# A change to a kernel

A Trainium2 kernel in Tile. Each change is traced through the code before it is run; then its result is given, and at the end why.

## The inputs

From the reference program:

~~~python
D_MODEL = 1024
BATCH = 1
SEQ = 512
DEPTH = 2
CTX_LEN = 256
GRID_W = 64
EPS = 1e-6
ROPE_BASE = 10000.0
Q_BLOCK = 128
f32 = jnp.float32
H_A = 4
DH_A = 64
DV_A = 2 * DH_A
A_W = H_A * DV_A
H_B = 4
DH_B = 128
B_W = H_B * DH_B
GDN_CHUNK = 64
CONV_K = 5
H_C = 8
DH_C = 128
WIN_R = 8
WIN_C = 16
MIX_ODD = H_C * DH_C
MIX_EVEN = A_W + B_W
EVEN_IN = 3 * A_W + 4 * B_W + 4 * H_B
EVEN_CUTS = [A_W, 2 * A_W, 3 * A_W, 3 * A_W + 3 * B_W, 3 * A_W + 4 * B_W]
FF_HIDDEN = ((8 * D_MODEL // 3 + 255) // 256) * 256
N_EVEN = (DEPTH + 1) // 2
N_ODD = DEPTH // 2
kernel_name = "hybrid_diffattn_gdn_natten_trunk"
_drawn_inputs = setup_inputs
def setup_inputs(seed: int = 0) -> dict:
    key = jax.random.key(seed)
    ks = jax.random.split(key, 24)
    d = D_MODEL
    nrm = lambda k, shape, s: jax.random.normal(k, shape, f32) * s
    dt = jnp.exp(jax.random.uniform(ks[17], (N_EVEN, 2, H_B), f32, math.log(1e-3), math.log(1e-1)))
    return {
        "x": nrm(ks[0], (BATCH, SEQ, d), 1.0),
        "c": nrm(ks[1], (BATCH, d), 1.0),
        "ctx": nrm(ks[2], (BATCH, CTX_LEN, d), 1.0),
        "c_ctx": nrm(ks[3], (d,), 1.0),
        "ada_w": nrm(ks[4], (DEPTH, d, 6 * d), 0.5 * d ** -0.5),
        "ada_b": nrm(ks[5], (DEPTH, 6 * d), 0.01),
        "norm_mix": 1.0 + nrm(ks[6], (DEPTH, d), 0.02),
        "norm_ffn": 1.0 + nrm(ks[7], (DEPTH, d), 0.02),
        "ffn_w_in": nrm(ks[8], (DEPTH, d, 2 * FF_HIDDEN), d ** -0.5),
        "ffn_w_out": nrm(ks[9], (DEPTH, FF_HIDDEN, d), FF_HIDDEN ** -0.5),
        "even_w_in": nrm(ks[10], (N_EVEN, d, EVEN_IN), d ** -0.5),
        "even_w_out": nrm(ks[11], (N_EVEN, MIX_EVEN, d), MIX_EVEN ** -0.5),
        "diff_qk_gain": 1.0 + nrm(ks[12], (N_EVEN, 2, DH_A), 0.02),
        "diff_lambda": nrm(ks[13], (N_EVEN, 4, DH_A), 0.1),
        "diff_subln": 1.0 + nrm(ks[14], (N_EVEN, DV_A), 0.02),
        "gdn_conv": nrm(ks[15], (N_EVEN, CONV_K, 3 * B_W), CONV_K ** -0.5),
        "gdn_a_log": jnp.log(jax.random.uniform(ks[16], (N_EVEN, 2, H_B), f32, 1.0, 16.0)),
        "gdn_dt_bias": dt + jnp.log(-jnp.expm1(-dt)),
        "gdn_norm": 1.0 + nrm(ks[18], (N_EVEN, DH_B), 0.02),
        "odd_w_in": nrm(ks[19], (N_ODD, d, 3 * MIX_ODD), d ** -0.5),
        "odd_w_out": nrm(ks[20], (N_ODD, MIX_ODD, d), MIX_ODD ** -0.5),
        "na_qk_gain": 1.0 + nrm(ks[21], (N_ODD, 2, DH_C), 0.02),
        "na_rpb": nrm(ks[22], (N_ODD, H_C, 2 * WIN_R - 1, 2 * WIN_C - 1), 0.02),
    }
def setup_inputs(seed=0):
    import zlib
    import numpy as np
    out = dict(_drawn_inputs(seed))
    spreads = {}
    factors = {'ada_b': 3.51,
     'norm_mix': 8.0,
     'norm_ffn': 6.656,
     'diff_qk_gain': 8.0,
     'diff_lambda': 8.0,
     'diff_subln': 58.067,
     'gdn_norm': 8.0,
     'na_qk_gain': 8.0,
     'na_rpb': 200.0}
    for name, (base, spread) in spreads.items():
        noise = np.random.default_rng([zlib.crc32(name.encode()), seed]).standard_normal(out[name].shape)
        drawn = base * np.exp(spread * noise) if base else spread * noise
        out[name] = __import__('jax').numpy.asarray(drawn.astype(out[name].dtype))
    for name, factor in factors.items():
        out[name] = (out[name] * factor).astype(out[name].dtype)
    return out
~~~

## The kernel

This version passes the check below. Parts that the changes do not touch are left out, as marked.

~~~python
import math
from contextlib import ExitStack
import concourse.bass as bass
import concourse.tile as tile
from concourse import mybir
F32 = mybir.dt.float32
F32R = mybir.dt.float32r
I32 = mybir.dt.int32
AF = mybir.ActivationFunctionType
ALU = mybir.AluOpType
AX = mybir.AxisListType
PSUM = bass.MemoryType.PSUM
D = 1024
NC_TOK = 256
NL_TOK = 512
NT = NC_TOK + NL_TOK
KT = 8
EPS = 1e-6
# ... lines 19 to 21 left out
LAT = slice(256, 768)
# ... lines 23 to 26 left out
def const_layout():
# ... lines 28 to 30 left out
    def add(name, a):
        a = np.ascontiguousarray(a, np.float32).reshape(128, -1)
        o = sum(x.shape[1] for x in parts)
        CONST_W[name] = (o, a.shape[1])
        parts.append(a)
# ... lines 36 to 50 left out
    col = (t % 64).astype(np.float32)
# ... lines 52 to 54 left out
    return np.concatenate(parts, axis=1)
# ... lines 56 to 58 left out
LAB = [""]
def lab(name):
    LAB[0] = name
    MARK(name)
# ... lines 63 to 70 left out
        self.done = set()
    def add(self, gen, prio, name=None, after=(), cls=0):
        self.s.append([gen, prio, self.t, name, set(after), name or "", cls])
# ... lines 74 to 97 left out
def build(tc, a, out, dbg=None):
    nc = tc.nc
    V, G, S, T, DMA = nc.vector, nc.gpsimd, nc.scalar, nc.tensor, nc.sync
    es = ExitStack()
    with es:
        cp = es.enter_context(tc.tile_pool(name="cp", bufs=1))
        hp = es.enter_context(tc.tile_pool(name="hp", bufs=1))
        wp = es.enter_context(tc.tile_pool(name="wp", bufs=4))
# ... lines 106 to 108 left out
        DMA.dma_start(out=cst, in_=a["cst"])
        def cc(name):
            o, n = CONST_W[name]
            return cst[:, o:o + n]
        ident, ones = cc("ident"), cc("le")[:, 127:128]
# ... lines 114 to 121 left out
            st = wp.tile([128, n], F32, name="st", tag="st", bufs=2)
# ... lines 123 to 127 left out
            hi = wp.tile([128, n], F32R, name="whi", tag="whi", bufs=3)
# ... lines 129 to 134 left out
        def mm3(ps, pairs, pace=0):
# ... lines 136 to 147 left out
        def rsqrt(pool, v, n, tag="rs"):
            y = pool.tile([128, n], F32, name="rs_y", tag=tag + "y")
            t = pool.tile([128, n], F32, name="rs_t", tag=tag + "t")
            vh = pool.tile([128, n], F32, name="rs_v", tag=tag + "v")
            V.tensor_scalar(out=y.bitcast(I32), in0=v.bitcast(I32), scalar1=1, scalar2=None, op0=ALU.logical_shift_right)
            V.tensor_scalar(out=y.bitcast(I32), in0=y.bitcast(I32), scalar1=-1.0, scalar2=float(0x5F375A86), op0=ALU.mult, op1=ALU.add)
            V.tensor_scalar(out=vh, in0=v, scalar1=-0.5, scalar2=None, op0=ALU.mult)
            for _ in range(3):
                V.tensor_tensor(out=t, in0=y, in1=y, op=ALU.mult)
                V.tensor_tensor(out=t, in0=t, in1=vh, op=ALU.mult)
                V.scalar_tensor_tensor(out=y, in0=t, scalar=1.5, in1=y, op0=ALU.add, op1=ALU.mult)
            return y
        scT = ct("scT", [128, KT, 32])
        V.memset(scT, 0.0)
        S.activation(out=scT[:, :, 0:2], in_=cvec, func=AF.Silu)
# ... lines 163 to 211 left out
        def norm_mod(x, av, sv, pool, psp, mk, lat_only=False, perm=False):
# ... lines 213 to 217 left out
            for k in range(KT):
                sq = ssq if k == 0 else pool.tile([128, NT], F32, name="sq", tag="sq", bufs=2)
# ... lines 220 to 226 left out
            t0 = tts[0]
# ... lines 228 to 238 left out
            for k in range(KT):
                t = pool.tile([128, NT], F32, name="nt", tag="nt", bufs=2)
                for s, sl in segs:
# ... lines 242 to 248 left out
                    V.scalar_tensor_tensor(
                        out=lo[k][:, sl], in0=t[:, sl], scalar=sv[s][:, k:k + 1], in1=hi[k][:, sl].bitcast(F32),
                        op0=ALU.add, op1=ALU.subtract,
                    )
            return hi, lo
        env = dict(locals())
        import types
        kx = types.SimpleNamespace(**env)
        dr = es.enter_context(tc.tile_pool(name="dr", bufs=1, space=bass.MemoryType.DRAM))
        kx.mixd = [dr.tile([128, NT], F32, name=f"mixd{i}", tag=f"mixd{i}") for i in range(4)]
        kx.mixa = [dr.tile([128, NT], F32, name=f"mixa{i}", tag=f"mixa{i}") for i in range(4)]
        kx.qkvd = [[dr.tile([128, 772], F32, name=f"qkvd{i}{z}", tag=f"qkvd{i}{z}") for z in range(3)] for i in range(4)]
        kx.x1d = [dr.tile([128, NT], F32, name=f"x1d{c}", tag=f"x1d{c}") for c in range(KT)]
        kx.rawd = [dr.tile([128, 6, 256], F32, name=f"rawd{i}", tag=f"rawd{i}") for i in range(6)]
        kx.sgd = [dr.tile([128, NT], F32, name=f"sgd{i}", tag=f"sgd{i}") for i in range(4)]
        with tc.tile_pool(name="x0", bufs=1) as x0p, tc.tile_pool(name="x0s", bufs=2, space=PSUM) as x0s:
            x = []
            for k in range(KT):
                t = x0p.tile([128, NT], F32, name=f"x0_{k}", tag=f"x0_{k}")
                DMA.dma_start(out=t, in_=a["xT"][:, k, :])
                x.append(t)
            def stage0(src, n):
                st = x0p.tile([128, n], F32, name="st0", tag="st0", bufs=12)
                if src is not None:
                    DMA.dma_start(out=st, in_=src)
# ... lines 274 to 278 left out
        if dbg == "h0":
            for k in range(KT):
                t = cp.tile([128, 512], F32, name="dbg", tag="dbg")
                V.tensor_tensor(out=t, in0=hi[k][:, LAT].bitcast(F32), in1=lo[k][:, LAT].bitcast(F32), op=ALU.add)
                DMA.dma_start(out=out[:, k, :], in_=t)
            return
        x = l0_mixer(kx, hi, lo, es)
        if dbg == "x1":
            for k in range(KT):
                DMA.dma_start(out=out[:, k, :], in_=x[k][:, LAT])
            return
        if dbg == "c1":
            for k in range(KT):
                DMA.dma_start(out=out[:, k, 0:256], in_=x[k][:, CTX])
                DMA.dma_start(out=out[:, k, 256:512], in_=x[k][:, CTX])
            return
        ffn(kx, x, 0, False)
        if dbg == "x2":
            for k in range(KT):
                DMA.dma_start(out=out[:, k, :], in_=x[k][:, LAT])
            return
        l1_mixer(kx, x)
        if dbg == "x3":
            for k in range(KT):
                DMA.dma_start(out=out[:, k, :], in_=x[k][:, LAT])
            return
        ffn(kx, x, 1, True)
        for k in range(KT):
            DMA.dma_start(out=out[:, k, :], in_=x[k][:, LAT])
def tok_off(c):
    return 128 * c if c < 2 else 260 + 128 * (c - 2)
def l0_mixer(kx, hi, lo, xes):
    tc, nc, a = kx.tc, kx.nc, kx.a
    V, G, S, T, DMA = nc.vector, nc.gpsimd, nc.scalar, nc.tensor, nc.sync
    DR = nc.sync
    cc, ident, ones, wsplit, mm3, rsqrt, scal = kx.cc, kx.ident, kx.ones, kx.wsplit, kx.mm3, kx.rsqrt, kx.scal
    es, es2, es3 = ExitStack(), ExitStack(), ExitStack()
    with es:
        dn = es.enter_context(tc.tile_pool(name="dn", bufs=1))
        dp = es.enter_context(tc.tile_pool(name="dp", bufs=2, space=PSUM))
        mp = es2.enter_context(tc.tile_pool(name="mp", bufs=1))
        ma = es3.enter_context(tc.tile_pool(name="ma", bufs=1, side="right"))
# ... lines 321 to 324 left out
        def mt(name, shape, bufs=1, dt=F32, tag=None):
            return mp.tile(shape, dt, name=name, tag=tag or name, bufs=bufs)
        def at(name, shape, bufs=1, dt=F32, tag=None):
            return ma.tile(shape, dt, name=name, tag=tag or name, bufs=bufs)
        def dps(n):
            return dp.tile([128, n], F32, name="d", tag="d")
# ... lines 331 to 334 left out
        def load(name, shape):
            t = mt(name, shape)
            DMA.dma_start(out=t, in_=a[name])
            return t
        lab("setup")
        convw = load("convw", [128, 12, 5])
        alog = load("alog", [128, 8])
        dtb = load("dtb", [128, 8])
        gdnn = load("gdnn", [128, 1])
        MB2 = mt("MB2", [112, 16, 16])
        Z = mt("Z", [112, 16, 16])
        V.memset(MB2, 0.0)
        V.memset(Z, 0.0)
        V.memset(Z.rearrange("p a b -> p (a b)")[:, 0:256:17], 1.0)
        zrow = mt("kin", [128, 772])[:, 0:768].rearrange("p (a b) -> p a b", b=128)
        V.memset(zrow, 0.0)
        xd = {}
        for d in range(2):
            for w in range(2):
                xd[d, w] = drp.tile([6 * CS], F32, name=f"xd{d}{w}", tag=f"xd{d}{w}")
# ... lines 355 to 360 stand in the diff
            wk = []
            for k0, k1 in ((0, 3), (3, 6), (6, 8)) if i == 0 else ((0, 4), (4, 8)):
                wh, wl = wsplit(a[f"w0v{i}"][:, k0 * n:k1 * n], (k1 - k0) * n)
                wk += [(wh[:, j * n:j * n + n], wl[:, j * n:j * n + n]) for j in range(k1 - k0)]
            for tt in range(6):
# ... lines 366 to 376 stand in the diff
            for sl in (CTX, LAT):
                ps = dps(sl.stop - sl.start)
                mm3(ps, [
                    (wh[:, k * 128:k * 128 + 128], wl[:, k * 128:k * 128 + 128], hi[k][:, sl], lo[k][:, sl])
# ... lines 381 to 384 left out
        def gates():
            lab("gates")
            n48 = [128, 6, 8]
            beta = mt("beta", n48)
            nbeta = mt("nbeta", n48)
# ... lines 390 to 393 left out
            ea = mt("ea", [128, 8])
            S.activation(out=ea, in_=alog, func=AF.Exp)
            gtmp = mt("kin", [128, 772])
            z, e, w, u = (gtmp[:, 48 * i:48 * i + 48].rearrange("p (t g) -> p t g", g=8) for i in range(4))
            V.tensor_tensor(out=z, in0=gts[:, :, 8:16], in1=dtb.unsqueeze(1).to_broadcast(n48), op=ALU.add)
# ... lines 399 to 411 left out
            la = mt("la", n48)
            V.scalar_tensor_tensor(
                out=la, in0=z, scalar=-1.0, in1=ea.unsqueeze(1).to_broadcast(n48), op0=ALU.mult, op1=ALU.mult
# ... lines 415 to 417 left out
            for d, (inc, exc) in enumerate((("le", "gt"), ("ge", "lt"))):
                r = la[:, :, 4 * d:4 * d + 4]
                T.matmul(out=gp[:, 0, :, 4 * d:4 * d + 4], lhsT=cc(inc), rhs=r, start=True, stop=True)
                T.matmul(out=gp[:, 1, :, 4 * d:4 * d + 4], lhsT=cc(exc), rhs=r, start=True, stop=True)
            T.matmul(out=gp[:, 2], lhsT=ones.to_broadcast([128, 128]), rhs=la, start=True, stop=True)
            ge = mt("gexp", [128, 3, 6, 8])
            S.activation(out=ge, in_=gp, func=AF.Exp)
            neg = mt("neg", n48)
            V.tensor_scalar(out=neg, in0=ge[:, 0], scalar1=-1.0, scalar2=None, op0=ALU.mult)
            gt_.update(beta=beta, nbeta=nbeta, la=la, eg=ge[:, 0], kgs=ge[:, 1], egl=ge[:, 2], neg=neg)
            yield 1100, 0
        def conv_unit(tix, src, dst):
            cin = dn.tile([128, 776], F32, name="cin", tag="cin", bufs=1)
            for o, n in ((0, 2), (258, 4), (774, 2)):
                V.memset(cin[:, o:o + n], 0.0)
            def ev(ps, sl):
                o = sl.start + (2 if sl.start == 0 else 6)
                S.activation(out=cin[:, o:o + ps.shape[1]], in_=ps, func=AF.Copy)
            yield from fm_unit(src, ev)
            cv = dn.tile([128, 772], F32, name="cv", tag="xc", bufs=1)
# ... lines 438 to 444 left out
        def transposes(src_of, dst_evict, gap=700, psf=pps):
            for hf in range(2):
                ps = psf([128, 3, 128])
                for i in range(3):
                    T.transpose(out=ps[:, i, :], in_=src_of(3 * hf + i), identity=ident)
                dst_evict(ps, hf)
                yield 330, (0 if hf == 0 else gap)
        def b_dense(h):
            lab(f"Bd{h}")
# ... lines 454 to 456 left out
        def b_pre(h):
            lab(f"Bp{h}")
            kr = mt("kin", [128, 772])
            DMA.dma_start(out=kr, in_=kx.qkvd[h][0])
            qT = mt("qT", [128, 772], bufs=2)
            DMA.dma_start(out=qT, in_=kx.qkvd[h][1])
            ss = mt("ss", [128, 12])
            ktok = mt("ktok", [128, 6, 128], bufs=2)
            def ev_k(ps, hf):
                S.activation(out=ktok[:, 3 * hf:3 * hf + 3, :], in_=ps, func=AF.Copy)
                for i in range(3):
                    c = 3 * hf + i
                    S.activation(out=ps[:, i, :], in_=ps[:, i, :], func=AF.Square, accum_out=ss[:, c:c + 1])
            def ev_q(ps, hf):
                for i in range(3):
                    c = 6 + 3 * hf + i
                    S.activation(out=ps[:, i, :], in_=ps[:, i, :], func=AF.Square, accum_out=ss[:, c:c + 1])
            yield from transposes(lambda c: kr[:, tok_off(c):tok_off(c) + 128], ev_k, 0, qps)
            yield from transposes(lambda c: qT[:, tok_off(c):tok_off(c) + 128], ev_q, 0, qps)
            V.tensor_scalar(out=ss, in0=ss, scalar1=EPS, scalar2=None, op0=ALU.add)
            r = rsqrt(mp, ss, 12, tag="l2")
            rq = mt("rq", [128, 6], bufs=2)
            V.tensor_scalar(out=rq, in0=r[:, 6:12], scalar1=128.0 ** -0.5, scalar2=None, op0=ALU.mult)
            G.tensor_tensor(out=ktok, in0=ktok, in1=r[:, 0:6].unsqueeze(2).to_broadcast([128, 6, 128]), op=ALU.mult)
            vr = mt("kin", [128, 772])
            DMA.dma_start(out=vr, in_=kx.qkvd[h][2])
            vtok = mt("vtok", [128, 6, 128], bufs=2)
            yield from transposes(
                lambda c: vr[:, tok_off(c):tok_off(c) + 128],
                lambda ps, hf: S.activation(out=vtok[:, 3 * hf:3 * hf + 3, :], in_=ps, func=AF.Copy), 5000, qps,
            )
            kT = mt("kT", [128, 6, 128])
            yield from transposes(
                lambda c: ktok[:, c, :],
                lambda ps, hf: S.activation(out=kT[:, 3 * hf:3 * hf + 3, :], in_=ps, func=AF.Copy), 700, qps,
            )
            lab(f"Bg{h}")
            decs = []
            for d in range(2):
                inc, exc = (("le", "gt"), ("ge", "lt"))[d]
                Lm = mt("kin", [128, 772])[:, 0:768].rearrange("p (a b) -> p a b", b=128)
                G.tensor_tensor(
                    out=Lm, in0=cc(exc).unsqueeze(1).to_broadcast([128, 6, 128]),
                    in1=gt_["la"][:, :, 4 * d + h:4 * d + h + 1].to_broadcast([128, 6, 128]), op=ALU.mult,
                )
                dec = mt("dec", [128, 6, 128], bufs=4)
                for hf in range(2):
                    ps = qps([128, 3, 128])
                    for i in range(3):
                        T.matmul(out=ps[:, i, :], lhsT=Lm[:, 3 * hf + i, :], rhs=cc(inc), start=True, stop=True)
                    S.activation(out=dec[:, 3 * hf:3 * hf + 3, :], in_=ps, func=AF.Exp)
                    yield 650, 0
                G.tensor_tensor(out=dec, in0=dec, in1=cc(inc).unsqueeze(1).to_broadcast([128, 6, 128]), op=ALU.mult)
                decs.append(dec)
            MB = mt("MB", [112, 256])
            aqs = [mt("aq", [128, 6, 128], bufs=4) for d in range(2)]
            for hf in range(2):
                h3 = slice(3 * hf, 3 * hf + 3)
                ps = qps([128, 3, 128])
                for i in range(3):
                    c = 3 * hf + i
                    T.matmul(out=ps[:, i, :], lhsT=kT[:, c, :], rhs=qT[:, tok_off(c):tok_off(c) + 128], start=True, stop=True)
                for d in range(2):
# ... lines 520 to 522 left out
                for i in range(3):
                    c = 3 * hf + i
                    T.matmul(out=ps[:, i, :], lhsT=kT[:, c, :], rhs=kT[:, c, :], start=True, stop=True)
                for d in range(2):
                    for i in range(3):
                        c = 3 * hf + i
                        V.scalar_tensor_tensor(
                            out=decs[d][:, c, :], in0=ps[:, i, :], scalar=gt_["nbeta"][:, c, 4 * d + h:4 * d + h + 1],
# ... lines 531 to 533 left out
            for d in range(2):
                md = drp.tile([6 * CS], F32, name="md", tag="md", bufs=2)
                DR.dma_start(out=full_ap(md), in_=decs[d])
                DR.dma_start(out=MB2[64:112] if d else MB[0:48, :].rearrange("p (j i) -> p j i", i=16), in_=diag_ap(md))
            NMs = decs
            yield 0, 8000
            lab(f"Bs{h}")
            V.tensor_copy(out=MB2[0:48], in_=MB[0:48].rearrange("p (j i) -> p i j", i=16))
            prod = mt("MB", [112, 256])
            for i in range(1, 16):
                pv = prod[:, 0:i * i].rearrange("p (c j) -> p c j", j=i)
                V.tensor_tensor(
                    out=pv, in0=MB2[:, i, 0:i].unsqueeze(1).to_broadcast([112, i, i]),
                    in1=Z[:, 0:i, 0:i].rearrange("p j c -> p c j"), op=ALU.mult,
                )
                V.tensor_reduce(out=Z[:, i, 0:i], in_=pv, op=ALU.add, axis=AX.X)
            ZT = mt("MB", [112, 16, 16])
            V.tensor_copy(out=ZT, in_=Z.rearrange("p a b -> p b a"))
            for d in range(2):
                for w in range(2):
                    src = Z if w == d else ZT
                    DR.dma_start(out=diag_ap(xd[d, w]), in_=src[64 * d:64 * d + 48])
            bst[h] = dict(qT=qT, rq=rq, ktok=ktok, kT=kT, vtok=vtok, aq=aqs, NM=NMs, X=[], Xt=[])
            yield 0, 10000
        def b_load(h):
            lab(f"Bl{h}")
            for d in range(2):
                X = mt("X", [128, 6, 128], bufs=2)
                Xt = mt("Xt", [128, 6, 128], bufs=4)
                DR.dma_start(out=X, in_=full_ap(xd[d, 0]))
                DR.dma_start(out=Xt, in_=full_ap(xd[d, 1]))
                bst[h]["X"].append(X)
                bst[h]["Xt"].append(Xt)
            yield 0, 4000
        def b_inv(h, d):
            lab(f"Bi{h}{d}")
            st = bst[h]
            X, Xt, NM = st["X"][d], st["Xt"][d], st["NM"][d]
            for b in (16, 32, 64):
                msk = cc(("yf" if d == 0 else "yb") + str(b))
                xsel = X.rearrange("p c (P two b) -> p (c P) two b", two=2, b=b)[:, :, d, :]
# ... lines 575 to 578 left out
                Y = mt("Y", [128, 6, 64], bufs=2)
                V.tensor_tensor(out=Y, in0=yp, in1=msk.unsqueeze(1).to_broadcast([128, 6, 64]), op=ALU.mult)
                yield 1300, 900
                if b == 64:
                    rows = slice(64 * d, 64 * d + 64)
                    for hf in range(2):
                        ps = pps([128, 3, 128])
                        for i in range(3):
                            T.matmul(out=ps[rows, i, :], lhsT=Y[:, 3 * hf + i, :], rhs=Xt[:, 3 * hf + i, :], start=True, stop=True)
                        xh = Xt[rows, 3 * hf:3 * hf + 3, :]
                        V.tensor_tensor(out=xh, in0=ps[rows], in1=xh, op=ALU.add)
                        yield 650, (0 if hf == 0 else 900)
# ... lines 591 to 596 left out
                yield from transposes(
                    lambda c: X[:, c, :],
                    lambda ps, hf: S.activation(out=Xt[:, 3 * hf:3 * hf + 3, :], in_=ps, func=AF.Copy), 900,
# ... lines 600 to 602 left out
        def b_scan(h, d):
            lab(f"Bsc{h}{d}")
            st = bst[h]
            if h not in oaccs:
                oaccs[h] = mt("oacc", [128, 6, 128], bufs=2)
                seens[h] = set()
            oacc, seen = oaccs[h], seens[h]
            qT, ktok, vtok = st["qT"], st["ktok"], st["vtok"]
            Xt, aq = st["Xt"][d], st["aq"][d]
            order = ([0, 1, 2, 3, 4, 5], [1, 0, 5, 4, 3, 2])[d]
            col = 4 * d + h
            Wt = st["NM"][d]
            for hf in range(2):
                h3 = slice(3 * hf, 3 * hf + 3)
                kn = mt("Y", [128, 6, 64], bufs=2).rearrange("p a b -> p (a b)").rearrange("p (a b) -> p a b", b=128)
                V.tensor_tensor(out=kn, in0=ktok[:, h3, :], in1=gt_["neg"][:, h3, col:col + 1].to_broadcast([128, 3, 128]), op=ALU.mult)
                ps = pps([128, 3, 128])
                for i in range(3):
                    T.matmul(out=ps[:, i, :], lhsT=kn[:, i, :], rhs=Xt[:, 3 * hf + i, :], start=True, stop=True)
                S.activation(out=Wt[:, h3, :], in_=ps, func=AF.Copy)
                yield 650, (0 if hf == 0 else 700)
            def accum(c, ps, scale=None):
# ... lines 625 to 630 left out
                else:
                    if scale is None:
                        V.tensor_copy(out=o, in_=ps)
                    else:
                        S.activation(out=o, in_=ps, func=AF.Copy, scale=scale)
                    seen.add(c)
            s0 = None
            for stp, c in enumerate(order):
                u = mt("u", [128, 128], bufs=2)
                up = pps([128, 2, 128])
                T.matmul(out=up[:, 0, :], lhsT=Xt[:, c, :], rhs=vtok[:, c, :], start=True, stop=s0 is None)
                if s0 is not None:
                    T.matmul(out=up[:, 0, :], lhsT=Wt[:, c, :], rhs=s0, start=False, stop=True)
                    T.matmul(out=up[:, 1, :], lhsT=qT[:, tok_off(c):tok_off(c) + 128], rhs=s0, start=True, stop=True)
                S.activation(out=u, in_=up[:, 0, :], func=AF.Copy, scale=gt_["beta"][:, c, col:col + 1])
                if s0 is not None:
                    accum(c, up[:, 1, :], gt_["eg"][:, c, col:col + 1])
                if stp < 5:
                    kg = mt("kg", [128, 128], bufs=2)
                    G.tensor_scalar(out=kg, in0=ktok[:, c, :], scalar1=gt_["kgs"][:, c, col:col + 1], scalar2=None, op0=ALU.mult)
                yield 650, 700
                so = pps([128, 2, 128])
                if stp < 5:
                    T.matmul(out=so[:, 0, :], lhsT=kg, rhs=u, start=True, stop=True)
                T.matmul(out=so[:, 1, :], lhsT=aq[:, c, :], rhs=u, start=True, stop=True)
                if stp < 5:
                    s1 = mt(f"s{d}", [128, 128], bufs=2)
                    if s0 is None:
                        V.tensor_copy(out=s1, in_=so[:, 0, :])
                    else:
                        V.scalar_tensor_tensor(
                            out=s1, in0=s0, scalar=gt_["egl"][:, c, col:col + 1], in1=so[:, 0, :], op0=ALU.mult, op1=ALU.add
# ... lines 663 to 666 left out
        def b_post(h):
            lab(f"postb{h}")
            yield from post(oaccs[h], bst[h]["rq"], gdnn, h, "b")
        def post(o, rq, gain, kt, tag):
            ss = mt("pss" + tag, [128, 6])
            junk = mt("u", [128, 128], bufs=2)
            for c in range(6):
                S.activation(out=junk, in_=o[:, c, :], func=AF.Square, accum_out=ss[:, c:c + 1])
            v = mt("pv" + tag, [128, 6])
            if rq is not None:
                V.tensor_tensor(out=ss, in0=ss, in1=rq, op=ALU.mult)
                V.tensor_tensor(out=ss, in0=ss, in1=rq, op=ALU.mult)
            V.tensor_scalar(out=v, in0=ss, scalar1=1.0 / 128.0, scalar2=EPS, op0=ALU.mult, op1=ALU.add)
            r = rsqrt(mp, v, 6, tag="po" + tag)
            if rq is not None:
                V.tensor_tensor(out=r, in0=r, in1=rq, op=ALU.mult)
            G.tensor_tensor(out=o, in0=o, in1=r.unsqueeze(2).to_broadcast([128, 6, 128]), op=ALU.mult)
            yield 0, 6000
            yield from transposes(
                lambda c: o[:, c, :],
                lambda ps, hf: S.activation(out=o[:, 3 * hf:3 * hf + 3, :], in_=ps, func=AF.Copy, scale=gain),
            )
            if kt == 3:
                last.append(o)
            else:
                S.dma_start(out=kx.mixd[kt], in_=o.rearrange("p c i -> p (c i)"))
        def a_dense(h):
            lab(f"Ad{h}")
            ws = [wsplit(a["w0qk"][h, half], 1024) for half in range(2)]
            for tt in range(6):
                ps = dps(256)
                mm3(ps, [
                    (hi[k][:, tt * 128:tt * 128 + 128], lo[k][:, tt * 128:tt * 128 + 128],
# ... lines 700 to 709 stand in the diff
            def ev(ps, sl):
                S.activation(out=sg[:, sl], in_=ps, func=AF.Silu)
            yield from fm_unit(a["w0g"][h], ev)
            S.dma_start(out=kx.sgd[h], in_=sg)
        def sps(shape):
            return sp.tile(shape, F32, name="t", tag="t")
        lab("setupA")
        again = at("again", [128, 2, 64])
        DMA.dma_start(out=again, in_=a["again"])
        dlam = at("dlam", [128, 4, 64], tag="e", bufs=2)
# ... lines 720 to 727 stand in the diff
        dl = dlam.rearrange("p (u w) f -> p u w f", w=2)
        V.tensor_tensor(out=lamt, in0=dl[:, :, 0, :], in1=dl[:, :, 1, :], op=ALU.mult)
        V.tensor_reduce(out=lam2, in_=lamt, op=ALU.add, axis=AX.X)
        S.activation(out=lam2, in_=lam2, func=AF.Exp)
        V.tensor_tensor(out=nlam, in0=lam2[:, 1:2], in1=lam2[:, 0:1], op=ALU.subtract)
        V.tensor_scalar(out=nlam, in0=nlam, scalar1=-LAM_INIT, scalar2=None, op0=ALU.add)
        subs = at("subs", [128, 1])
        V.tensor_scalar(out=subs, in0=subl, scalar1=1.0 - LAM_INIT, scalar2=None, op0=ALU.mult)
        def etile():
            return at("e", [128, NT], bufs=2)
        def a_attn(h):
            lab(f"Ap{h}")
            vo = 128 * (h % 2)
            vt = at("av", [128, 6, 128])
# ... lines 742 to 776 stand in the diff
            class U:
                pass
            def score(u, m):
                if m == 0:
                    u.E, u.acc = [], at("aac", [128, 2], bufs=2)
                    u.nm = at("anm", [128, 2], bufs=2)
                E = etile()
                u.E.append(E)
                n = 128 * u.nk
                ps = sp.tile([128, 1024], F32, name="S", tag="S")
                o = 0
                for sl in u.segs:
                    w = sl.stop - sl.start
                    T.matmul(out=ps[:, o:o + w], lhsT=qTt[64 * m:64 * m + 64, u.tt, :], rhs=kf[64 * m:64 * m + 64, sl], start=True, stop=True)
                    o += w
                nm = u.nm[:, m:m + 1]
                V.tensor_reduce(out=nm, in_=ps[:, 0:n], op=ALU.max, axis=AX.X)
                V.tensor_scalar(out=nm, in0=nm, scalar1=-0.125, scalar2=None, op0=ALU.mult)
                S.activation(out=E[:, 0:n], in_=ps[:, 0:n], func=AF.Exp, scale=0.125, bias=nm, accum_out=u.acc[:, m:m + 1])
                return (1300 if u.lat else 430), 1500
            def comb(u):
                u.r12 = at("ar12", [128, 2], bufs=2)
                cf = at("acf", [128, 1], bufs=2)
                V.reciprocal(out=u.r12, in_=u.acc)
                V.scalar_tensor_tensor(out=cf, in0=u.acc[:, 0:1], scalar=nlam, in1=u.r12[:, 1:2], op0=ALU.mult, op1=ALU.mult)
# ... lines 802 to 804 left out
            def fin(u):
                PT = at("PT", [128, 6, 128])
                for k0 in range(0, u.nk, 3):
                    n = min(3, u.nk - k0)
                    ps = sps([128, 3, 128])
                    for i in range(n):
                        T.transpose(out=ps[:, i, :], in_=u.E[1][:, 128 * (k0 + i):128 * (k0 + i) + 128], identity=ident)
                    S.activation(out=PT[:, k0:k0 + n, :], in_=ps[:, 0:n, :], func=AF.Copy)
                    yield 330, 300
                ov = sps([128, 128])
                for i in range(u.nk):
                    T.matmul(out=ov, lhsT=PT[:, i, :], rhs=vt[:, u.kts[i], :], start=(i == 0), stop=(i == u.nk - 1))
                S.activation(out=osb[:, u.tt, :], in_=ov, func=AF.Copy, scale=u.r12[:, 0:1])
                yield 215 * u.nk, 0
            prev = None
            for tt in (2, 3, 4, 5, 0, 1):
                u = U()
                u.tt, u.lat = tt, tt >= 2
# ... lines 823 to 826 left out
                if prev:
                    yield from fin(prev)
# ... lines 829 to 831 left out
            yield from fin(prev)
            lab(f"posta{h}")
            ss = at("pss", [128, 6])
            junk = etile()[:, 0:128]
            for c in range(6):
                S.activation(out=junk, in_=osb[:, c, :], func=AF.Square, accum_out=ss[:, c:c + 1])
            V.tensor_scalar(out=ss, in0=ss, scalar1=1.0 / 128.0, scalar2=EPS, op0=ALU.mult, op1=ALU.add)
            r = rsqrt(ma, ss, 6, tag="apo")
            G.tensor_tensor(out=osb, in0=osb, in1=r.unsqueeze(2).to_broadcast([128, 6, 128]), op=ALU.mult)
            mo = at("PT", [128, 6, 128])
            yield 0, 4000
            for hf in range(2):
                ps = sps([128, 3, 128])
                for i in range(3):
                    T.transpose(out=ps[:, i, :], in_=osb[:, 3 * hf + i, :], identity=ident)
                S.activation(out=mo[:, 3 * hf:3 * hf + 3, :], in_=ps, func=AF.Copy, scale=subs)
# ... lines 848 to 850 left out
        DENSE = 3
        def adas():
            for l, b in ((0, 1), (0, 2)):
                yield from kx.ada_gen(l, b, psp=dp, mk="d", gap=0, kg=1)
        ada_it = adas()
        def filled(gen, n):
            for y in gen:
                yield y
                keep = LAB[0]
                for _ in range(n):
                    next(ada_it, None)
                lab(keep)
        hi2, lo2 = {}, {}
        def split(k, m):
            hi2[k] = kx.hp.tile([128, NT], F32R, name=f"hhi{k}", tag=f"hhi{k}")
            lo2[k] = kx.hp.tile([128, NT], F32R, name=f"hlo{k}", tag=f"hlo{k}")
            S.activation(out=hi2[k], in_=m, func=AF.Copy)
            V.tensor_tensor(out=lo2[k], in0=m, in1=hi2[k].bitcast(F32), op=ALU.subtract)
        def mix_in(k, src, gate=None):
            m = kx.wstage(None, 1024)[:, 0:NT]
            DMA.dma_start(out=m, in_=src)
            if gate is not None:
                g = kx.wstage(None, 1024)[:, 0:NT]
                DMA.dma_start(out=g, in_=gate)
                G.tensor_tensor(out=m, in0=m, in1=g, op=ALU.mult)
            split(k, m)
        def out_part(xc, c, wh, wl, wo, kts):
            for s, sl in ((1, CTX), (0, LAT)):
                ps = dps(sl.stop - sl.start)
# ... lines 880 to 886 left out
        def out1():
            lab("out1")
            for k in range(6):
                if k < 3:
                    mix_in(k, kx.mixa[k])
                else:
                    mix_in(k, kx.mixd[k - 3], kx.sgd[k - 3])
            for c in range(KT):
                xc = dn.tile([128, 776], F32, name="xc", tag=("cin", "xc")[c % 2])[:, 0:NT]
                DMA.dma_start(out=xc, in_=a["xT"][:, c, :])
                wh, wl = wsplit(a["w0outa"][c], 768)
# ... lines 898 to 911 stand in the diff
            w.add(b_load(h), 0, f"load{h}", {f"pre{h}"} | ({f"inv{h - 1}0", f"inv{h - 1}1"} if h else set()), 0)
            for d in range(2):
# ... lines 914 to 920 stand in the diff
        es3.close()
        xp = xes.enter_context(tc.tile_pool(name="xp", bufs=1, side="right"))
        x = [xp.tile([128, NT], F32, name=f"x{k}", tag=f"x{k}") for k in range(KT)]
        lab("out2")
        mix_in(6, kx.mixa[3])
        g = kx.wstage(None, 1024)[:, 0:NT]
        DMA.dma_start(out=g, in_=kx.sgd[3])
        m = last[0].rearrange("p c i -> p (c i)")
        V.tensor_tensor(out=m, in0=m, in1=g, op=ALU.mult)
        split(7, m)
        for z in range(2):
            wh, wl = wsplit(a["w0outb"][z], 1024)
            for c in range(4 * z, 4 * z + 4):
                DMA.dma_start(out=x[c], in_=kx.x1d[c])
                out_part(x[c], c, wh, wl, 256 * (c % 4), [6, 7])
# ... lines 936 to 941 stand in the diff
    return bass.AP(f.tensor, f.offset, [[128, 128], [CS, 6], [1, 128]])
def diag_ap(t):
    f = t[:]
    return bass.AP(f.tensor, f.offset, [[16 * 128 + 16, 48], [128, 16], [1, 16]])
def ffn(kx, x, l, lat_only):
    tc, nc, a = kx.tc, kx.nc, kx.a
    V, G, S, T, DMA = nc.vector, nc.gpsimd, nc.scalar, nc.tensor, nc.sync
    scal = kx.scal
    segs = [(0, LAT)] if lat_only else [(1, CTX), (0, LAT)]
    with tc.tile_pool(name="fp", bufs=2) as fp, tc.tile_pool(name="fs", bufs=2, space=PSUM) as fs:
# ... lines 952 to 954 left out
        def astage(src, n):
            st = fp.tile([128, n], F32, name="ast", tag="ast", bufs=2)
            DMA.dma_start(out=st, in_=src)
            return st
        def adas():
            for b in range(3):
                yield from kx.ada_gen(1, b, fs, "ax", stage=astage, kg=KT)
# ... lines 962 to 964 left out
        for gi, (t0, ng) in enumerate(GROUPS):
            mids = []
            for t in range(t0, t0 + ng):
                ws = []
                for z in range(2):
                    ada_step()
                    lab(f"ffi{l}{gi}")
                    ws.append(kx.wsplit(a["wfi"][l, t, z], 1024))
                mh = fp.tile([128, NT], F32R, name="mh", tag="mh", bufs=8)
                ml = fp.tile([128, NT], F32R, name="ml", tag="ml", bufs=8)
                for s, sl in segs:
                    n = sl.stop - sl.start
                    pss = []
                    for z in range(2):
# ... lines 979 to 984 left out
                        pss.append(ps)
# ... lines 986 to 988 left out
                    S.activation(out=mh[:, sl], in_=sg, func=AF.Copy)
                    V.tensor_tensor(out=ml[:, sl], in0=sg, in1=mh[:, sl].bitcast(F32), op=ALU.subtract)
                mids.append((mh, ml))
            for c in range(KT):
                ada_step()
                lab(f"ffo{l}{gi}")
# ... lines 995 to 1006 left out
def l1_mixer(kx, x):
    tc, nc, a = kx.tc, kx.nc, kx.a
    V, G, S, T, DMA = nc.vector, nc.gpsimd, nc.scalar, nc.tensor, nc.sync
    scal, ident, mm3, wsplit = kx.scal, kx.ident, kx.mm3, kx.wsplit
    with tc.tile_pool(name="l1n", bufs=1) as np_, tc.tile_pool(name="l1ns", bufs=2, space=PSUM) as nps:
# ... lines 1012 to 1014 left out
    with tc.tile_pool(name="l1", bufs=2) as lp, tc.tile_pool(name="l1d", bufs=3, space=PSUM) as dp, \
            tc.tile_pool(name="l1s", bufs=2, space=PSUM) as sp, tc.tile_pool(name="l1m", bufs=3, space=PSUM) as pp:
        nag = lp.tile([128, 2], F32, name="nag", tag="nag", bufs=1)
        DMA.dma_start(out=nag, in_=a["nag"])
# ... lines 1019 to 1029 left out
        def head(h, qraw):
            hp2 = h % 2
            lab(f"L{h}d")
            raw = lp.tile([128, 10, 128], F32, name="raw", tag="raw", bufs=1)
# ... lines 1034 to 1044 left out
            sq = lp.tile([128, 10, 128], F32, name="sq", tag="sq", bufs=1)
            S.activation(out=sq[:, 0:6, :], in_=raw[:, 0:6, :], func=AF.Square)
            S.activation(out=sq[:, 6:10, :], in_=qraw[:, :, 128 * hp2:128 * hp2 + 128], func=AF.Square)
            ss = lp.tile([128, 10], F32, name="ss", tag="ss", bufs=1)
# ... lines 1049 to 1116 left out
        for c in range(KT):
# ... lines 1118 to 1122 left out
            xv = x[c][:, LAT].rearrange("p (r c) -> p r c", r=8)
# ... lines 1124 to 1161 left out
    for gi, (t0, ng) in enumerate(GROUPS):
# ... lines 1163 to 1209 left out
~~~

## The check

Each version is built for the chip and then run in the instruction-level simulator with its race detector on. The run must end, and the outputs must be finite and agree with the reference within bounds. A version can fail by a data race, a semaphore race, a deadlock, NaN or inf, wrong values, a read of memory that it has not written, or a refusal by the build. The simulator fills memory that was never written with NaN and refuses most reads of bytes that still belong to an earlier tile. Tile gives a tile its slot at its first write; tiles of one tag take their slots in the order in which the code first writes them, while other ready work may be reordered; a deadlock over slots is found when the kernel is built.

## Change 1, to the kernel above

~~~diff
--- before.py
+++ after.py
@@ -355,6 +355,16 @@
                 DR.dma_start(out=full_ap(xd[d, w]), in_=zrow)
         gts = mt("gts", [128, 6, 16])
         gt_ = {}
+        def rawt():
+            return dn.tile([128, 2, 256], F32, name="ar", tag="ar", bufs=2)
+        later = []
+        def aged(gen):
+            for y in gen:
+                yield y
+                for it in later:
+                    it[0] -= 1
+                while later and later[0][0] <= 0:
+                    later.pop(0)[1]()
         def vpair(i):
             lab("vpair")
             n = 272 if i == 0 else 256
@@ -366,11 +376,13 @@
                 ts = slice(tt * 128, tt * 128 + 128)
                 ps = dps(n)
                 mm3(ps, [(hi[k][:, ts], lo[k][:, ts], wk[k][0], wk[k][1]) for k in range(KT)])
-                ar = dn.tile([128, 256], F32, name="ar", tag="ar", bufs=2)
-                S.activation(out=ar, in_=ps[:, 0:256], func=AF.Copy)
+                if tt % 2 == 0:
+                    ar = rawt()
+                S.activation(out=ar[:, tt % 2, :], in_=ps[:, 0:256], func=AF.Copy)
                 if i == 0:
                     V.tensor_copy(out=gts[:, tt, :], in_=ps[:, 256:272])
-                S.dma_start(out=kx.rawd[4 + i][:, tt, :], in_=ar)
+                if tt % 2:
+                    S.dma_start(out=kx.rawd[4 + i][:, tt - 1:tt + 1, :], in_=ar)
                 yield 2600, 0
         def fm_unit(src, evict):
             wh, wl = wsplit(src, 1024)
@@ -700,10 +712,57 @@
                      ws[k // 4][0][:, (k % 4) * 256:(k % 4) * 256 + 256], ws[k // 4][1][:, (k % 4) * 256:(k % 4) * 256 + 256])
                     for k in range(KT)
                 ])
-                ar = dn.tile([128, 256], F32, name="ar", tag="ar", bufs=2)
-                S.activation(out=ar, in_=ps, func=AF.Copy)
-                S.dma_start(out=kx.rawd[h][:, tt, :], in_=ar)
+                if tt % 2 == 0:
+                    ar = rawt()
+                S.activation(out=ar[:, tt % 2, :], in_=ps, func=AF.Copy)
+                if tt % 2:
+                    a_prep(h, tt - 1, ar)
                 yield 2600, 0
+        def scratch():
+            return dn.tile([128, 776], F32, name="scr", tag="cin", bufs=1)[:, 0:NT]
+        def a_prep(h, t0, ar):
+            lab(f"Ap{h}")
+            ss = at("ass", [128, 8])
+            sq = scratch()[:, 0:512]
+            S.activation(out=sq, in_=ar.rearrange("p t i -> p (t i)"), func=AF.Square)
+            V.tensor_reduce(out=ss, in_=sq.rearrange("p (g f) -> p g f", f=64), op=ALU.add, axis=AX.X)
+            V.tensor_scalar(out=ss, in0=ss, scalar1=1.0 / 64.0, scalar2=EPS, op0=ALU.mult, op1=ALU.add)
+            r = rsqrt(ma, ss, 8, tag="ar")
+            rg = ar.rearrange("p t (g f) -> p (t g) f", f=64)
+            G.tensor_tensor(out=rg, in0=rg, in1=r.unsqueeze(2).to_broadcast([128, 8, 64]), op=ALU.mult)
+            for z in range(2):
+                av = ar[:, :, 128 * z:128 * z + 128].rearrange("p t (m f) -> p t m f", f=64)
+                G.tensor_tensor(out=av, in0=av, in1=again[:, z, :].unsqueeze(1).unsqueeze(1).to_broadcast([128, 2, 2, 64]), op=ALU.mult)
+            if t0 >= 2:
+                xv = ar.rearrange("p t (g f two) -> p t g f two", g=4, two=2)
+                x0, x1 = xv[:, :, :, :, 0], xv[:, :, :, :, 1]
+                cosv, sinv = (
+                    cc(n).rearrange("p (t f) -> p t f", f=32)[:, t0 - 2:t0, :].unsqueeze(2).to_broadcast([128, 2, 4, 32])
+                    for n in ("cos", "sin")
+                )
+                tmp = scratch()[:, 0:512].rearrange("p (i t g f) -> p i t g f", i=2, t=2, g=4)
+                ta, tb = tmp[:, 0], tmp[:, 1]
+                V.tensor_tensor(out=ta, in0=x0, in1=sinv, op=ALU.mult)
+                G.tensor_tensor(out=tb, in0=x1, in1=sinv, op=ALU.mult)
+                V.tensor_tensor(out=x0, in0=x0, in1=cosv, op=ALU.mult)
+                G.tensor_tensor(out=x1, in0=x1, in1=cosv, op=ALU.mult)
+                V.tensor_tensor(out=x0, in0=x0, in1=tb, op=ALU.subtract)
+                V.tensor_tensor(out=x1, in0=x1, in1=ta, op=ALU.add)
+            def fin():
+                keep = LAB[0]
+                lab(f"Ap{h}")
+                for z in range(2):
+                    ps = dps(256).rearrange("p (t i) -> p t i", i=128)
+                    av = ar[:, :, 128 * z:128 * z + 128]
+                    for i in range(2):
+                        T.transpose(out=ps[:, i, :], in_=av[:, i, :], identity=ident)
+                    S.activation(out=av, in_=ps, func=AF.Copy)
+                S.dma_start(out=kx.rawd[h][:, t0:t0 + 2, :], in_=ar)
+                if t0 == 4:
+                    w.done.add(f"Ap{h}")
+                lab(keep)
+            later.append([DEFER, fin])
+            lab(f"Ad{h}")
         def g_unit(h):
             lab(f"G{h}")
             sg = dn.tile([128, 776], F32, name="cin", tag="cin", bufs=1)[:, 0:NT]
@@ -720,8 +779,6 @@
         DMA.dma_start(out=dlam, in_=a["dlam"])
         subl = at("subl", [128, 1])
         DMA.dma_start(out=subl, in_=a["subl"])
-        cosv = cc("cos").rearrange("p (t f) -> p t f", f=32).unsqueeze(2).to_broadcast([128, 4, 2, 32])
-        sinv = cc("sin").rearrange("p (t f) -> p t f", f=32).unsqueeze(2).to_broadcast([128, 4, 2, 32])
         lamt = at("lamt", [128, 2, 64], tag="e", bufs=2)
         lam2 = at("lam2", [128, 2])
         nlam = at("nlam", [128, 1])
@@ -742,35 +799,9 @@
             DMA.dma_start(out=vt, in_=kx.rawd[4 + h // 2][:, :, vo:vo + 128])
             qTt = at("aqT", [128, 6, 128])
             kTt = at("akT", [128, 6, 128])
-            for z, dst in ((1, kTt), (0, qTt)):
-                zs = slice(128 * z, 128 * z + 128)
-                raw = at("araw", [128, 6, 128])
-                DMA.dma_start(out=raw, in_=kx.rawd[h][:, :, zs])
-                ss = at("ass", [128, 12])
-                sq = etile()
-                S.activation(out=sq.rearrange("p (t i) -> p t i", i=128), in_=raw, func=AF.Square)
-                V.tensor_reduce(out=ss, in_=sq.rearrange("p (g f) -> p g f", f=64), op=ALU.add, axis=AX.X)
-                V.tensor_scalar(out=ss, in0=ss, scalar1=1.0 / 64.0, scalar2=EPS, op0=ALU.mult, op1=ALU.add)
-                r = rsqrt(ma, ss, 12, tag="ar")
-                r12 = raw.rearrange("p t (m f) -> p (t m) f", m=2)
-                G.tensor_tensor(out=r12, in0=r12, in1=r.unsqueeze(2).to_broadcast([128, 12, 64]), op=ALU.mult)
-                G.tensor_tensor(out=r12, in0=r12, in1=again[:, z, :].unsqueeze(1).to_broadcast([128, 12, 64]), op=ALU.mult)
-                xv = raw[:, 2:6, :].rearrange("p t (m f two) -> p t m f two", m=2, two=2)
-                x0, x1 = xv[:, :, :, :, 0], xv[:, :, :, :, 1]
-                ta, tb = (etile()[:, 0:512].rearrange("p (i t m f) -> p i t m f", i=2, t=4, m=2) for _ in range(2))
-                V.tensor_tensor(out=ta[:, 0], in0=x0, in1=cosv, op=ALU.mult)
-                G.tensor_tensor(out=ta[:, 1], in0=x1, in1=sinv, op=ALU.mult)
-                V.tensor_tensor(out=tb[:, 0], in0=x0, in1=sinv, op=ALU.mult)
-                G.tensor_tensor(out=tb[:, 1], in0=x1, in1=cosv, op=ALU.mult)
-                V.tensor_tensor(out=x0, in0=ta[:, 0], in1=ta[:, 1], op=ALU.subtract)
-                V.tensor_tensor(out=x1, in0=tb[:, 0], in1=tb[:, 1], op=ALU.add)
-                yield 0, 8000
-                for hf in range(2):
-                    ps = sps([128, 3, 128])
-                    for i in range(3):
-                        T.transpose(out=ps[:, i, :], in_=raw[:, 3 * hf + i, :], identity=ident)
-                    S.activation(out=dst[:, 3 * hf:3 * hf + 3, :], in_=ps, func=AF.Copy)
-                    yield 330, 200
+            DMA.dma_start(out=kTt, in_=kx.rawd[h][:, :, 128:256])
+            DMA.dma_start(out=qTt, in_=kx.rawd[h][:, :, 0:128])
+            yield 0, 3000
             lab(f"Aa{h}")
             kf = kTt.rearrange("p t i -> p (t i)")
             osb = at("osb", [128, 6, 128])
@@ -898,14 +929,14 @@
                 out_part(xc, c, wh, wl, 0, range(6))
                 DMA.dma_start(out=kx.x1d[c], in_=xc)
                 yield 6000, 0
-        w.add(vpair(0), 0, "vp0", (), DENSE)
+        w.add(aged(vpair(0)), 0, "vp0", (), DENSE)
         w.add(gates(), 0, "gates", ("vp0",), 1)
         units = [("Bd0", b_dense(0), ("vp0",)), ("Ad0", a_dense(0), ()), ("Bd1", b_dense(1), ()), ("Bd2", b_dense(2), ()),
                  ("Ad1", a_dense(1), ()), ("vp1", vpair(1), ()), ("Bd3", b_dense(3), ()), ("Ad2", a_dense(2), ()),
                  ("Ad3", a_dense(3), ()), ("G0", filled(g_unit(0), 4), ()), ("G1", filled(g_unit(1), 4), ()), ("G2", filled(g_unit(2), 4), ()),
                  ("G3", filled(g_unit(3), 4), ()), ("out1", filled(out1(), 2), ("att2", "post2"))]
         for i, (nm, gen, deps) in enumerate(units):
-            w.add(gen, 10 + i, nm, deps, DENSE)
+            w.add(aged(gen), 10 + i, nm, deps, DENSE)
         w.add(ada_it, 30, "ada", ("out1",), DENSE)
         for h in range(4):
             w.add(b_pre(h), 1, f"pre{h}", {f"Bd{h}", "gates"} | ({f"pre{h - 1}"} if h else set()), 1)
@@ -914,7 +945,7 @@
                 w.add(b_inv(h, d), 3, f"inv{h}{d}", {f"load{h}"}, 0)
                 w.add(b_scan(h, d), 2, f"scan{h}{d}", {f"inv{h}{d}"}, 0)
             w.add(b_post(h), 4, f"post{h}", {f"scan{h}0", f"scan{h}1"}, 0)
-            deps = {f"Ad{h}"} | ({"vp1"} if h == 2 else set()) | ({f"att{h - 1}"} if h else set())
+            deps = {f"Ap{h}"} | ({"vp1"} if h == 2 else set()) | ({f"att{h - 1}"} if h else set())
             w.add(a_attn(h), 5, f"att{h}", deps, 2)
         w.run()
         tc.cur_priority = w.pc[DENSE]
@@ -936,6 +967,7 @@
         es2.close()
         w.close()
     return x
+DEFER = 6
 CS = 8 * (16 * 128 + 16)
 def full_ap(t):
     f = t[:]
~~~

### Trace

1. The diff, hunk by hunk.
 - Hunk 1 adds `rawt()`: pool `dn`, tag `ar`, `bufs=2`, shape [128, 2, 256] (2 KiB per partition). It also adds the list `later` and the wrapper `aged`.
 - Hunk 2, `vpair`: one `ar` tile per two token tiles, and one store of `rawd[4 + i][:, tt - 1:tt + 1, :]`.
 - Hunk 3, `a_dense`: the same pairing, then `a_prep(h, tt - 1, ar)`. New are `scratch()` (tag `cin`, one buffer), `ass` [128, 8], `rsqrt` of width 8 and the deferred `fin`, which uses `dps(256)` (PSUM tag `d`, two buffers).
 - Hunk 4 removes the `cosv`, `sinv` views of width [128, 4, 2, 32].
 - Hunk 5, `a_attn`: the prep block goes, and two loads into `kTt` and `qTt` replace it.
 - Hunk 6: dense units are wrapped in `aged`. `att` depends on `Ap{h}` in place of `Ad{h}`.
 - Hunk 7: `DEFER = 6`.

2. `vpair` pairing. At tt=0 a tile X is taken and half 0 is written; at tt=1 half 1 is written and `rawd[4 + i][:, 0:2, :]` is stored. At tt=2 and 3 tile Y goes to rows 2:4, and at tt=4 and 5 the next tile goes to rows 4:6. X's last access is the store at tt=1, traced before the third tile's first write at tt=4, so the two slots rotate. Both halves are written before the store by `S.activation(out=ar[:, tt % 2, :], ...)`. This hunk closes on that line.

3. Indices and operands of `a_prep`. `sq` is [128, 512], viewed as 8 groups of 64, which matches `ass` [128, 8] and the [128, 8, 64] broadcast. The groups per token tile are q0, q1, k0, k1, so `128 * z` selects the right pair for `again[:, z, :]`. For t0=2 the cosine slice is 0:2, for t0=4 it is 2:4, and t0=0 (context) skips rotation. Rotation: `ta` = x0·sin and `tb` = x1·sin are both formed before x0 and x1 are overwritten; the results are x0·cos − tb and x1·cos + ta, the same as in the removed block. The GpSimd operands are all SBUF (`ar`, `r`, `again`, constants, scratch), and the Trainium skill's GPSIMD reference bars that engine only from PSUM. `again` is loaded in the setup, before `w.run()`. No fault here.

4. Layout after `fin`. Each [128 tokens, 128 channels] block is transposed and copied back over `av`, so `rawd[h][:, t, 0:128]` becomes channels by tokens. `kTt` takes columns 128:256 and `qTt` 0:128, the form that `score` reads. `Ap{h}` is added to `w.done` only when t0 == 4, after all three stores are traced, if callbacks run in list order. `while later and later[0][0] <= 0` pops from the front, so they do.

5. Does the deferral fit two `ar` slots? Take Ad0 on entry with `later` empty (vp0 and Bd0 append nothing), and name its tiles A (tt 0, 1), B (tt 2, 3), C (tt 4, 5). `aged` decrements after each resumed yield.
 - tt=0: A half 0 written.
 - tt=1: A half 1, `a_prep` appends [6, finA]; yield, A=5.
 - tt=2: B half 0; yield, A=4.
 - tt=3: B half 1, [6, finB]; yield, A=3, B=5.
 - tt=4: C half 0 written by `S.activation(out=ar[:, tt % 2, :], in_=ps, func=AF.Copy)`; yield, A=2, B=4.
 - tt=5: C half 1, [6, finC]; yield, A=1, B=3, C=5.
 - The next dense unit (Bd1): one yield, A=0, and finA is traced only then.
 So C's first write precedes finA in the code, while A and B still have accessors to come (transpose reads, copy back, store). Tag `ar` then has three live tiles on two slots.

6. Can the scheduler rescue this by moving finA ahead of C's first write? Slots are granted at first write, and A's release depends on all of its accessors, finA's included. finA's transposes write `ps = dps(256)`, tag `d`, in `dp` with `bufs=2`. First writes within a tag keep code order, so finA's `d` tiles come after those of tt=4, tt=5 and Bd1's first unit.
 - The `d` tiles of tt=2 and tt=3 are freed by the copies into B, which has the second slot. The tiles of tt=4 and tt=5 then take both `d` slots through their matmuls.
 - The `d` tile of tt=4 is freed only when its copy into C half 0 is done. That copy needs A's or B's `ar` slot.
 - The `d` tile of tt=5 is freed only by the copy into C half 1, the same wait.
 - Bd1's `d` tile, and after it finA's two, wait for one of these slots.
 The ring is: C waits for A's release, A waits for finA's transposes, those wait for a `d` slot, and both `d` slots wait for C. B's release is no way out, as finB comes later still on the same tag.

7. Could other yields age A sooner? `aged` is applied only to `vpair(0)` and to the `units` list; the B-side and attention generators outside it do not decrement. For finA to be traced before tt=4, three more dense yields would have to be interleaved between tt=1 and tt=4. The units have distinct priorities 10 + i in one class `DENSE`. The worker's selection lines are left out, so strict sequence is not shown in print; the rising priorities indicate it. The count holds again for Ad1, Ad2 and Ad3, so one sequential run is enough.

8. `scratch()` shares tag `cin` with `conv_unit`, `g_unit` and `out1`, one buffer. Its tiles are read only within the same `a_prep` call, never in `fin`, so they are released before the next `cin` tile. It adds no further ring of its own.

9. Removed block and new loads. `araw` and its uses of `etile` go together. The new loads read `rawd[h]`, whose writers are the three stores in `fin`, traced before `att{h}` through `Ap{h}`. Space: `ar` grows by 2 KiB and `araw` (3 KiB) leaves another pool; the total cannot be formed from the print.

10. Ranking. The arithmetic, layout and engine legality close. The fault met first is the slot ring of steps 5 and 6: three `ar` tiles with pending `fin` work on two buffers, with the `d` tag's first-write order preventing the early `fin` from going first. It does not depend on timing, and it is found when the kernel is built. The remaining doubt is the unseen worker order in step 7. The forecast is a deadlock over slots.

Verdict before the run: it deadlocks (chance of passing: 6 in 100).

### Result

The version deadlocked.

~~~text
DeadlockException: Deadlock detected!
Tile av_3964 (needed by I-3965, InstDMACopy from kernel.py::799) is waiting for a slot of tag 'av' (without tag= or offset=, a tile's tag is its name) of pool 'ma' (bufs=1); all of that tag's slots are held by av_1566.
Tile ar_1233 (needed by I-1234, InstActivation from kernel.py::717) is waiting for a slot of tag 'ar' (without tag= or offset=, a tile's tag is its name) of pool 'dn' (bufs=2); all of that tag's slots are held by ar_1081, ar_994.
Tile d_1301 (needed by I-1302, InstMatmult from kernel.py::140) is waiting for a slot of tag 'd' (without tag= or offset=, a tile's tag is its name) of pool 'dp' (bufs=2); all of that tag's slots are held by d_1208, d_1235.
Tile st_2713 (needed by I-2714, InstDMACopy from kernel.py::124) is waiting for a slot of tag 'st' (without tag= or offset=, a tile's tag is its name) of pool 'wp' (bufs=2); all of that tag's slots are held by st_1919, st_2527.
Tile whi_1921 (needed by I-1923, InstActivation from kernel.py::130) is waiting for a slot of tag 'whi' (without tag= or offset=, a tile's tag is its name) of pool 'wp' (bufs=3); all of that tag's slots are held by whi_1297, whi_1414, whi_1493.
Tile kg_2152 (needed by I-2153, InstTensorScalarPtr from kernel.py::662) is waiting for a slot of tag 'kg' (without tag= or offset=, a tile's tag is its name) of pool 'mp' (bufs=2); all of that tag's slots are held by kg_2105, kg_2114.
If the tiles on a line above must be live at the same time, raise bufs= for their tag or give some of them another tag.
  line 1237, in kernel: with tile.TileContext(nc, schedule_with_timeline_sim=True) as tc:
~~~

## Trying a fix

Steps 5 and 6 found this ring: ar_1233 is C, ar_994 and ar_1081 are A and B, and d_1208, d_1235 hold `d` before d_1301. The repair must trace finA before tt=4. `DEFER = 3` does so without another 2 KiB buffer.

~~~diff
--- before.py
+++ after.py
@@ -968,5 +968,5 @@
         w.close()
     return x
-DEFER = 6
+DEFER = 3
 CS = 8 * (16 * 128 + 16)
 def full_ap(t):
~~~

finA follows the yields of tt=1, 2 and 3, so it precedes C; finB follows tt=5. finC follows the second yield of the next unit, before a consecutive `a_dense` or `vpair` needs another `ar` slot at tt=2. At most two `ar` tiles therefore stay pending, and no space is added. The left-out worker order, a `cin` tile held across a switch of units, or a fault hidden by the build deadlock remain risks. Chance of passing: 84 in 100.

The patched version passed the check.

The run confirms that the ring over slots is gone; it shows nothing of a chip, where the patched version was not run. The patch cures the fault and keeps the deferral, with three dense yields in place of six between the prep and its transposes. "The repair must trace finA before tt=4" is too strong: by count, with units in sequence, four `ar` buffers would also fit `DEFER = 6`, untried and at 4 KiB more per partition.

## Why change 1 failed

The check's text gives the order: a tag's tiles get slots in the order of their first writes. A slot frees only after its tile's last access, and a deferred `fin` is such an access. Here it cannot be moved ahead of the waiting copies, because its transposes need `d` slots that those copies hold, so the deferral has to fit the buffers that `rawt()` gives. The earlier kernel stored each `ar` tile at once, before the next was taken, which protected it.

On a chip. The build stops while the instructions are being ordered, so no program exists and nothing reaches a chip.

The trace in hindsight. Steps 5 and 6 decided it, and the recount agrees: six decrements are needed, and only three fall before tt=4. The patched version, which changes that count alone, passed.

Step 1 numbers the last hunks wrongly: it puts the `att` dependency in hunk 6 and ends at "Hunk 7: `DEFER = 6`". The diff has eight hunks; the `att` dependency is in the seventh, and `DEFER` is the eighth.

Step 7 rested on the left-out worker selection and inferred sequence from priorities. The results agree with that inference but do not show the worker's order. The space total in step 9 stays unformed; the patch adds none. No second fault showed.

To carry over. When a tile's last use is deferred by a count of yields, count how many tiles of its tag are first written before that use, across the next unit too, and check whether the deferred work needs a second tag that the waiting work already holds.
